# A change to a kernel

A Trainium2 kernel in raw Bass. Each change is traced through the code before it is run; then its result is given, and at the end why.

## The inputs

From the reference program:

~~~python
D_MODEL = 1024
BATCH = 1
SEQ = 256
DEPTH = 2
DEC_BATCH = 8
DEC_SEQ = 4
PAST_LEN = 2048
PAGE_SIZE = 128
CHUNK = 128
A_GROUPS = 8
A_GROUP_DIM = 128
D_A = A_GROUPS * A_GROUP_DIM
D_B = D_MODEL
CONV_W = 31
N_MEM = 256
M_HEADS = 4
M_HEAD_DIM = 256
D_M = M_HEADS * M_HEAD_DIM
PEER_HEADS = 8
PEER_KEY_DIM = 128
PEER_HALF = PEER_KEY_DIM // 2
N_KEYS = 128
N_EXPERTS = N_KEYS * N_KEYS
PEER_TOPK = 16
PEER_BLOCK = 256
EPS = 1e-6
SPLITS = [D_A, 2 * D_A, 2 * D_A + D_B, 2 * D_A + 2 * D_B, 2 * D_A + 2 * D_B + D_M,
          2 * D_A + 2 * D_B + D_M + D_MODEL, 2 * D_A + 2 * D_B + D_M + 2 * D_MODEL]
D_IN = 2 * D_A + 2 * D_B + D_M + 3 * D_MODEL
kernel_name = 'hybrid_sgu_conformer_peer_decoder_step'
_drawn_inputs = setup_inputs
def setup_inputs(seed: int = 0) -> dict:
    key = jax.random.key(seed)
    ks = iter(jax.random.split(key, 40))
    f32 = jnp.float32
    def nrm(shape, scale):
        return jax.random.normal(next(ks), shape, f32) * scale
    def gain(shape):
        return 1.0 + 0.05 * jax.random.normal(next(ks), shape, f32)
    return {
        'x_prompt': nrm((BATCH, SEQ, D_MODEL), 1.0),
        'x_sample': nrm((DEC_BATCH, DEC_SEQ, D_MODEL), 1.0),
        'mem_prompt': nrm((BATCH, N_MEM, D_MODEL), 1.0),
        'cache_mem_k': nrm((DEPTH, DEC_BATCH, N_MEM, M_HEADS, M_HEAD_DIM), 1.0),
        'cache_mem_v': nrm((DEPTH, DEC_BATCH, N_MEM, M_HEADS, M_HEAD_DIM), 1.0),
        'state_conv': nrm((DEPTH, DEC_BATCH, CONV_W - 1, D_B), 0.5),
        'norm_mix_g': gain((DEPTH, D_MODEL)),
        'w_in': nrm((DEPTH, D_MODEL, D_IN), D_MODEL ** -0.5),
        'a_ln_g': gain((DEPTH, D_A)),
        'a_ln_b': nrm((DEPTH, D_A), 0.02),
        'a_ws': nrm((DEPTH, A_GROUPS, CHUNK, CHUNK), 0.5 * CHUNK ** -0.5),
        'a_bs': gain((DEPTH, A_GROUPS, CHUNK)),
        'b_conv_w': nrm((DEPTH, CONV_W, D_B), CONV_W ** -0.5),
        'b_conv_b': nrm((DEPTH, D_B), 0.02),
        'b_ln_g': gain((DEPTH, D_B)),
        'b_ln_b': nrm((DEPTH, D_B), 0.02),
        'mem_norm_g': gain((DEPTH, D_MODEL)),
        'w_mem_k': nrm((DEPTH, D_MODEL, D_M), D_MODEL ** -0.5),
        'w_mem_v': nrm((DEPTH, D_MODEL, D_M), D_MODEL ** -0.5),
        'w_o_a': nrm((DEPTH, D_A, D_MODEL), D_A ** -0.5),
        'w_o_b': nrm((DEPTH, D_B, D_MODEL), D_B ** -0.5),
        'w_o_m': nrm((DEPTH, D_M, D_MODEL), D_M ** -0.5),
        'w_out': nrm((DEPTH, D_MODEL, D_MODEL), 0.5 * D_MODEL ** -0.5),
        'norm_ffn_g': gain((DEPTH, D_MODEL)),
        'peer_wq': nrm((DEPTH, D_MODEL, PEER_HEADS * PEER_KEY_DIM), D_MODEL ** -0.5),
        'peer_keys': nrm((DEPTH, PEER_HEADS, 2, N_KEYS, PEER_HALF), PEER_HALF ** -0.5),
        'peer_u': nrm((DEPTH, N_EXPERTS, D_MODEL), D_MODEL ** -0.5),
        'peer_v': nrm((DEPTH, N_EXPERTS, D_MODEL), (PEER_HEADS * PEER_TOPK) ** -0.5),
        'final_norm_g': gain((D_MODEL,)),
    }
def setup_inputs(seed=0):
    import zlib
    import numpy as np
    out = dict(_drawn_inputs(seed))
    spreads = {}
    factors = {'a_ln_b': 2.787,
     'a_bs': 4.172,
     'b_conv_b': 4.812,
     'b_ln_g': 3.731,
     'b_ln_b': 8.0,
     'norm_ffn_g': 3.812}
    for name, (base, spread) in spreads.items():
        noise = np.random.default_rng([zlib.crc32(name.encode()), seed]).standard_normal(out[name].shape)
        drawn = base * np.exp(spread * noise) if base else spread * noise
        out[name] = __import__('jax').numpy.asarray(drawn.astype(out[name].dtype))
    for name, factor in factors.items():
        out[name] = (out[name] * factor).astype(out[name].dtype)
    return out
~~~

## The kernel

This version passes the check below. Parts that the changes do not touch are left out, as marked.

~~~python
from contextlib import ExitStack
import numpy as np
import concourse.bass as bass
from concourse import mybir
F32 = mybir.dt.float32
U32 = mybir.dt.uint32
ALU = mybir.AluOpType
ACT = mybir.ActivationFunctionType
AX = mybir.AxisListType
P = 128
DEPTH = 2
D = 1024
KB = D // P
T_S = 32
NSEQ, DSEQ = 8, 4
TILES = 3
CONV_W = 31
PAST = CONV_W - 1
M = 256
HEADS, HD = 4, 256
EPS = 1e-6
PH, NK, TOPK = 8, 128, 16
NEXP = NK * NK
NEG = -3.0e38
PORTIONS = 2 * DEPTH
COLS = (P, P + T_S)
TB = ((0,), (1, 2))
GROUPS = (4, 5)
STEPS = (8, 10)
FIRST = [sum(STEPS[i % 2] for i in range(m)) for m in range(PORTIONS + 1)]
NSTEP = FIRST[PORTIONS]
PAIRS = 8
SLOTS = 5
SCORE_SLOTS = 10
GROUP = []
for _m in range(PORTIONS):
    _t = [(2, P, 0)] if _m % 2 else []
    _t += [(_m % 2, 32 * _j, 32 * _j) for _j in range(4)]
    GROUP += [(_m,) + _g for _g in _t]
def items(m):
    if m % 2 == 0:
        kinds = [("glu", 8), ("mk", 4), ("mv", 4), ("q", 4), ("va", 4), ("mg", 0, 8), ("ua", 4), ("mg", 8, 24),
                 ("out", 4), ("ffn", 1), ("wq", 4), ("keys", 1)]
    else:
        kinds = [("glu", 8), ("q", 4), ("ck", 8), ("va", 4), ("cv", 8), ("mg", 0, 8), ("ua", 4), ("mg", 8, 24),
                 ("out", 4), ("ffn", 1), ("wq", 4), ("keys", 1)]
    return [(m, k[0], i) for k in kinds for i in range(*k[1:])]
ITEMS = [it for m in range(PORTIONS) for it in items(m)]
ITEM = {it: n for n, it in enumerate(ITEMS)}
RING = 4
WKIND = [("glu", 8), ("mk", 4), ("mv", 4), ("q", 4), ("va", 4), ("ua", 4), ("mg", 24), ("out", 4), ("wq", 4)]
WROW = {}
# ... lines 53 to 55 left out
NW = len(WROW)
PER = dict(
    sq=(1, 2), ms=(1, 2), rt=(1, 2), xrow=(1, 2), pe_xt=(2, 3), xnt=(2, 3), head=(1, 1),
    pe_glu=(16, 16), sig=(8, 8), glu=(8, 8),
    memsq=(1, 0), pe_memsq=(1, 0), memvar=(1, 0), rt_mem=(1, 0), memn=(8, 0), pe_mk=(8, 0), kt=(8, 0), pe_mv=(8, 0), vm=(8, 0),
    pe_q=(8, 8), q=(8, 8), pe_s=(4, 4), nm=(4, 4), pexp=(4, 4), p=(4, 4), pe_pt=(4, 4), pt=(4, 4), pe_o=(4, 4), o=(4, 4),
    conv_s=(0, 1), seq_zero=(0, 1), qz=(0, 1), pe_sk=(0, 8), nm_s=(0, 1), pexp_s=(0, 1), p_s=(0, 1), pe_pts=(0, 1), pt_s=(0, 1),
    pz=(0, 1), pe_so=(0, 8), osel=(0, 1), pe_ot=(0, 1), o_s=(0, 1),
    pe_va=(4, 8), va=(4, 8), lnv=(1, 1), rt_ln=(1, 2), ln_norm=(1, 2), ln_g=(1, 2), ln_done=(1, 2),
    pe_ua=(8, 8), ua=(8, 8), ws_masked=(1, 2), pe_sgu=(8, 8), ya=(8, 8),
    conv=(1, 1), pe_csum=(1, 1), cd=(1, 1), csq=(1, 1), pe_csq=(1, 1), cvar=(1, 1), rt_c=(1, 1), cn=(1, 1), yb=(8, 8),
    pe_mg=(48, 48), gsig=(24, 24), mg=(24, 24), pe_out=(4, 8), xo=(4, 8),
    sq_f=(1, 2), ms_f=(1, 2), rt_f=(1, 2), xfrow=(1, 2), pe_xt2=(2, 3), xnt2=(2, 3),
    pe_wq=(8, 8), pq=(8, 8), pe_sc=STEPS, score=STEPS,
)
RUN = ("ids", "cmax", "gexp", "dots", "gel", "diag", "v_used", "xrep", "xadd")
def at(name, m, k):
    return sum(PER[name][i % 2] for i in range(m)) + k
def freed(m, kind, i):
    nt = len(TB[m % 2])
    name, k = {"glu": ("pe_glu", 2 * i + 2), "mk": ("pe_mk", 2 * i + 2), "mv": ("pe_mv", 2 * i + 2), "q": ("pe_q", 2 * i + 2),
               "ck": ("pe_sk", i + 1), "va": ("pe_va", nt * (i + 1)), "cv": ("pe_so", i + 1), "mg": ("pe_mg", 2 * i + 2),
               "ua": ("pe_ua", 2 * i + 2), "out": ("pe_out", nt * (i + 1)), "ffn": ("xfrow", nt), "wq": ("pe_wq", 2 * i + 2),
               "keys": ("pe_sc", STEPS[m % 2])}[kind]
    return name, at(name, m, k)
def parts(p):
    h = (3.6, 4.4)[p]
    out = [("tr", 6)] + [(f"glu{c}", h) for c in range(8)]
    if p == 0:
        out += [(f"mk{i}", 6.9) for i in range(4)] + [(f"mv{i}", 6.9) for i in range(4)]
    out += [(f"q{i}", h) for i in range(4)] + [(f"at{i}", 4) for i in range(8)]
    if p:
        out += [(f"sk{n}", 2.5) for n in range(8)]
    out += [(f"va{i}", (3.5, 6.9)[p]) for i in range(4)]
    if p:
        out += [("pts", 3)] + [(f"sv{n}", 2.5) for n in range(8)] + [("ot", 3)]
    out += [(f"mg{i}", h) for i in range(8)] + [(f"ua{i}", h) for i in range(4)] + [(f"sg{i}", 2.5) for i in range(4)]
    out += [(f"mg{i}", h) for i in (8, 9)] + [("csum", 4)] + [(f"mg{i}", h) for i in (10, 11, 12)] + [("csq", 5)]
    out += [(f"mg{i}", h) for i in range(13, 24)] + [(f"out{i}", (3.5, 6.9)[p]) for i in range(4)]
    out += [("tr2", 12)] + [(f"wq{i}", h) for i in range(4)] + [(f"sc{k}", 1) for k in range(STEPS[p])]
    return out
PLACE = []
for _p in range(2):
    _at, _place = 0.0, {}
    for _name, _cost in parts(_p):
        _place[_name] = _at
        _at += _cost
    _place["end"] = _at
    PLACE.append(_place)
LEAD, TAIL = 2, 14
def reach(m, u):
    last = PAIRS * STEPS[(m - 1) % 2] - TAIL
    return PLACE[m % 2]["end"] * (u - LEAD) / (last - LEAD) if u < last else 1e9
def stepper(work):
    head = [next(work, None)]
    def upto(limit):
        while head[0] is not None and head[0] <= limit:
            head[0] = next(work, None)
    return upto
def build(nc, x_in, consts_in, mem_in, cache_in, state_in, w_in, small_in, rows_in, ffn_in, fing_in, ws_in, wss_in, bs_in,
          keys_in, uv_in, y_out, memk_out, memv_out, convp_out, convs_out, vn_out):
    with ExitStack() as ctx:
        def sb(name, shape, dt=F32):
            return ctx.enter_context(nc.sbuf_tensor(name, shape, dt))
        def sem(name):
            return ctx.enter_context(nc.semaphore(name))
        S = {name: sem("s_" + name) for name in tuple(PER) + RUN}
        w_landed = [sem(f"w_landed{i}") for i in range(RING)]
        uv_landed = [sem(f"uv_landed{i}") for i in range(SLOTS)]
        x_landed = [sem(f"x_landed{t}") for t in range(TILES)]
        consts_landed, small_landed, rows_landed = sem("consts_landed"), sem("small_landed"), sem("rows_landed")
        mem_landed, state_landed, ws_landed, kv_landed = sem("mem_landed"), sem("state_landed"), sem("ws_landed"), sem("kv_landed")
        fing_landed, y_rows = sem("fing_landed"), sem("y_rows")
        kv_stored, conv_stored, vn_stored, y_stored = sem("kv_stored"), sem("conv_stored"), sem("vn_stored"), sem("y_stored")
        sq_y, ms_y, rt_y = sem("sq_y"), sem("ms_y"), sem("rt_y")
        uv_region = sb("uv", [P, 2 * SLOTS * 2 * D])
        uvbuf = [uv_region[:, 2 * D * i:2 * D * (i + 1)] for i in range(2 * SLOTS)]
        ring_region = sb("ring", [P, RING * 2 * D])
        ring = [ring_region[:, 2 * D * i:2 * D * (i + 1)] for i in range(RING)]
        x = sb("x", [P, TILES, D])
        consts = sb("consts", [P, 2 * P + 32 + 16])
        ident, ones = consts[:, 0:P], consts[:, P:2 * P]
        fold = consts[:, 2 * P:2 * P + 32]
        iota16 = consts[:, 2 * P + 32:2 * P + 48]
        small = sb("small", [P, KB * CONV_W + 5 * KB])
        wconv = small[:, 0:KB * CONV_W].rearrange("p (c w) -> p c w", c=KB)
        g_mix, g_mem, conv_b, bln_g, bln_b = (small[:, KB * (CONV_W + i):KB * (CONV_W + i + 1)] for i in range(5))
        bs8 = sb("bs8", [KB, P])
        def feature(name):
            return sb(name, [P, KB, COLS[1]])
        xnT, yMA, yB, merged = feature("xnT"), feature("yMA"), feature("yB"), feature("merged")
        merged_flat = merged[:, :, :].rearrange("p c t -> p (c t)")
        prob = [merged_flat[:, M * i:M * (i + 1)] for i in range(2)]
        probT = [merged_flat[:, M * (2 + i):M * (3 + i)] for i in range(2)]
        osel = merged_flat[:, 4 * M:5 * M]
        y_rows_buf = [yMA[:, :, :].rearrange("p c t -> p (c t)")[:, 0:D], yB[:, :, :].rearrange("p c t -> p (c t)")[:, 0:D],
                      merged_flat[0:T_S, 0:D]]
        rb_mem = merged_flat[:, 0:M]
        ext_p = sb("ext_p", [P, KB, PAST + P])
        ext_s_flat = sb("ext_s", [P, KB * NSEQ * (PAST + DSEQ)])[:, :]
        ext_s = ext_s_flat.rearrange("p (c n t) -> p c n t", c=KB, n=NSEQ)
# ... lines 157 to 182 left out
        def cut(n):
            taken[0] += n
            return pick[:, taken[0] - n:taken[0]]
        top_v, top_if, cand_v, ab_f, pick_k = cut(32), cut(32), cut(16), cut(32), cut(32)
        eid_f, gexp, gate, hid, gel = cut(16), cut(16), cut(32), cut(32), cut(32)
# ... lines 188 to 200 left out
        bank = [ctx.enter_context(nc.psum_tensor(f"bank{i}", [P, 512], F32)) for i in range(8)]
        vbank, B = bank[0:2], bank[2:8]
        block = ctx.enter_context(nc.Block())
        ROWS = (P, T_S)
        AT = (0, P)
        def landed(m, kind, i):
            n = ITEM[m, kind, i]
            return w_landed[n % RING], 16 * (n // RING + 1)
        def buf(m, kind, i):
            return ring[ITEM[m, kind, i] % RING]
        @block.sync
        def _(sp):
            def load(m, kind, i):
# ... lines 214 to 223 left out
                elif kind in ("ck", "cv"):
                    r = 2 * NSEQ * l + (NSEQ if kind == "cv" else 0) + i
                    sp.dma_start(to, cache_in[P * r:P * (r + 1), :]).then_inc(w_landed[n % RING], 16)
                else:
                    r = NW * l + WROW[kind, i]
                    sp.dma_start(to, w_in[P * r:P * (r + 1), :]).then_inc(w_landed[n % RING], 16)
# ... lines 230 to 291 left out
        def _(pool):
            def gather(t):
                s, k, b = t // PAIRS, t % PAIRS, t % SLOTS
                pool.wait_ge(S["ids"], s + 1)
                if t >= SLOTS:
                    pool.wait_ge(S["v_used"], t - SLOTS + 1)
                for i in range(2):
                    c = 16 * (s % 2) + 2 * k + i
                    nc.gpsimd.indirect_dma_start(
                        out=uvbuf[2 * b + i], out_offset=None, in_=uv_in,
                        in_offset=bass.IndirectOffsetOnAxis(ap=ids[:, c:c + 1], axis=0),
                    ).then_inc(uv_landed[b], 16)
            def mixing(m):
                l, p = m // 2, m % 2
                place = PLACE[p]
                yield place["tr"]
                if m:
                    pool.wait_ge(S["conv"], at("conv", m, 0))
                if p == 0:
                    if m:
                        pool.wait_ge(conv_stored, 32 * l)
                    nc.gpsimd.memset(ext_p[:, :, 0:PAST], 0.0).then_inc(S["head"], 1)
                else:
                    pool.wait_ge(S["glu"], at("glu", m, 0))
                    nc.gpsimd.tensor_copy(ext_p[:, :, 0:PAST], ext_p[:, :, P:P + PAST]).then_inc(S["head"], 1)
                if p:
                    yield place["at3"]
                    pool.wait_ge(S["conv_s"], at("conv_s", m, 1))
                    pool.wait_ge(conv_stored, 32 * (l + 1))
                    nc.gpsimd.memset(ext_s_flat[:, 0:256 * NSEQ], 0.0).then_inc(S["seq_zero"], 1)
                    pool.wait_ge(S["seq_zero"], at("seq_zero", m, 1))
                    pool.wait_ge(S["q"], at("q", m, 8))
                    nc.gpsimd.tensor_copy(seqz_own, yMA[:, :, P:P + T_S].rearrange("p b (n t) -> p n b t", n=NSEQ)).then_inc(S["qz"], 1)
                    yield place["pts"]
                    pool.wait_ge(S["pe_sk"], at("pe_sk", m, NSEQ))
                    pool.wait_ge(S["pt_s"], at("pt_s", m, 1))
                    nc.gpsimd.tensor_copy(seqz_own, probT[0].rearrange("p (b n t) -> p n b t", b=8, n=NSEQ)).then_inc(S["pz"], 1)
                yield place["mg0"]
                pool.wait_ge(rows_landed, 16 * (m + 1))
                for t in range(1 + p):
                    r = ROWS[t]
                    pool.wait_ge(S["ln_norm"], at("ln_norm", m, t + 1))
                    nc.gpsimd.tensor_tensor(vn[t], vn[t], a_ln_g[0:r], ALU.mult).then_inc(S["ln_g"], 1)
                    pool.wait_ge(S["ln_g"], at("ln_g", m, t + 1))
                    nc.gpsimd.tensor_tensor(vn[t], vn[t], a_ln_b[0:r], ALU.add).then_inc(S["ln_done"], 1)
                yield place["mg7"]
                pool.wait_ge(ws_landed, 48 * l + (48 if p else 16))
                nc.gpsimd.affine_select(out=wsT, in_=wsT, compare_op=ALU.is_ge, fill=0.0, base=0,
                                        pattern=[[0, KB], [1, P]], channel_multiplier=-1).then_inc(S["ws_masked"], 1)
                if p:
                    nc.gpsimd.affine_select(out=wsS, in_=wsS, compare_op=ALU.is_ge, fill=0.0, base=0,
                                            pattern=[[0, KB], [1, T_S]], channel_multiplier=-1).then_inc(S["ws_masked"], 1)
            stepper(mixing(0))(1e9)
            for t in range(SLOTS):
                gather(t)
            for m in range(PORTIONS):
                mix = stepper(mixing(m + 1)) if m + 1 < PORTIONS else None
                for u in range(PAIRS * STEPS[m % 2]):
                    t = PAIRS * FIRST[m] + u
                    if t + SLOTS < PAIRS * NSTEP:
                        gather(t + SLOTS)
                    if mix:
                        mix(reach(m + 1, u - 1))
        @block.scalar
        def _(act):
            def A(out, in_, func, name, bias=0.0, scale=1.0, accum=None):
                ins = nc.scalar.activation(out, in_, func, bias=bias, scale=scale, **({} if accum is None else {"accum_out": accum}))
                return ins.then_inc(S[name], 1)
            def mixing(m):
                l, p = m // 2, m % 2
                place, nt, tiles = PLACE[p], COLS[p], TB[p]
                yield place["tr"]
                if m:
                    act.wait_ge(S["pe_sc"], at("pe_sc", m, 0))
                for i, t in enumerate(tiles):
                    r = ROWS[i]
                    act.wait_ge(x_landed[t], 16)
                    if m >= 2:
                        act.wait_ge(S["xadd"], sum(GROUPS[j % 2] for j in range(m - 1)))
                    A(xr[i], x[0:r, t], ACT.Square, "sq", accum=ssq[0:r, t:t + 1])
                for i, t in enumerate(tiles):
                    r = ROWS[i]
                    act.wait_ge(S["ms"], at("ms", m, i + 1))
                    A(rt[0:r, t:t + 1], msq[0:r, t:t + 1], ACT.Sqrt, "rt")
                for c in range(KB):
                    yield place[f"glu{c}"]
                    act.wait_ge(S["pe_glu"], at("pe_glu", m, 2 * c + 1))
                    if c >= 2:
                        act.wait_ge(S["glu"], at("glu", m, c - 1))
                    A(sg[:, c % 2, 0:nt], B[c % 2][:, 0:nt], ACT.Sigmoid, "sig")
                    if p == 0 and c == 1:
                        act.wait_ge(mem_landed, 16 * (l + 1))
                        act.wait_ge(S["pe_xt"], at("pe_xt", m, 2))
                        A(kT, memT, ACT.Square, "memsq")
                    if p == 0 and c == 3:
                        act.wait_ge(S["memvar"], at("memvar", m, 1))
                        A(rb_mem, rb_mem, ACT.Sqrt, "rt_mem")
                if p == 0:
                    for b in range(KB):
                        if b % 2 == 0:
                            yield place[f"mk{b // 2}"]
                        act.wait_ge(S["pe_mk"], at("pe_mk", m, b + 1))
                        A(kT[:, b], B[4 + b % 2][:, 0:M], ACT.Copy, "kt")
                    for r in range(8):
                        if r % 2 == 0:
                            yield place[f"mv{r // 2}"]
# ... lines 398 to 404 left out
                def weigh(h):
                    act.wait_ge(S["nm"], at("nm", m, h + 1))
                    if h >= 2:
                        act.wait_ge(S["pe_pt"], at("pe_pt", m, h - 1))
                    A(prob[h % 2], B[2 + h % 2][:, 0:M], ACT.Exp, "pexp", bias=nmax[:, h % 2:h % 2 + 1], scale=HD ** -0.5,
                      accum=rsum[:, h % 2:h % 2 + 1])
                def turned(h):
                    act.wait_ge(S["pe_pt"], at("pe_pt", m, h + 1))
                    if h >= 2:
                        act.wait_ge(S["pe_o"], at("pe_o", m, h - 1))
                    A(probT[h % 2], B[0][:, 0:M], ACT.Copy, "pt")
                def mixed(h):
                    act.wait_ge(S["pe_o"], at("pe_o", m, h + 1))
                    A(yMA[:, 2 * h:2 * h + 2, 0:P], B[4 + h % 2][:, 0:256].rearrange("p (c t) -> p c t", c=2), ACT.Copy, "o")
# ... lines 419 to 455 left out
                if p:
# ... lines 457 to 465 left out
                    A(yMA[:, :, P:P + T_S].rearrange("p (h d) t -> p h d t", h=HEADS),
                      B[0][:, 0:256].rearrange("p (d h t) -> p h d t", d=2, h=HEADS), ACT.Copy, "o_s")
                def gates(first, last):
                    for c in range(first, last):
                        yield place[f"mg{c}"]
                        act.wait_ge(S["pe_mg"], at("pe_mg", m, 2 * c + 1))
                        if c >= 2:
                            act.wait_ge(S["mg"], at("mg", m, c - 1))
                        A(sg[:, c % 2, 0:nt], B[c % 2][:, 0:nt], ACT.Sigmoid, "gsig")
# ... lines 475 to 502 left out
                    act.wait_ge(S["ms_f"], at("ms_f", m, i + 1))
                    A(rt[0:r, t:t + 1], msq[0:r, t:t + 1], ACT.Sqrt, "rt_f")
                yield place["tr2"]
                for i in range(2):
                    act.wait_ge(S["pe_xt2"], at("pe_xt2", m, i + 1))
                    A(xnT[:, 4 * i:4 * i + 4, 0:P], B[i][:, :].rearrange("p (k t) -> p k t", k=4), ACT.Copy, "xnt2")
                if p:
                    act.wait_ge(S["pe_xt2"], at("pe_xt2", m, 3))
                    A(xnT[:, :, P:P + T_S], B[2][:, 0:256].rearrange("p (k t) -> p k t", k=8), ACT.Copy, "xnt2")
                for h in range(PH):
                    if h % 2 == 0:
                        yield place[f"wq{h // 2}"]
                    act.wait_ge(S["pe_wq"], at("pe_wq", m, h + 1))
                    A(pqT[:, h, 0:nt], B[4 + h % 2][:, 0:nt], ACT.Copy, "pq")
                for k in range(STEPS[p]):
                    yield place[f"sc{k}"]
                    s = FIRST[m] + k
                    act.wait_ge(S["pe_sc"], at("pe_sc", m, k + 1))
                    if s >= SCORE_SLOTS:
                        act.wait_ge(S["cmax"], s - SCORE_SLOTS + 1)
                    A(scores[:, s % SCORE_SLOTS], B[2 + k % 2][:, 0:256], ACT.Copy, "score")
            def repeat_rows(gg, i):
                m, t, _, r0 = GROUP[gg]
                if i == 0:
                    act.wait_ge(S["xfrow"], at("xfrow", m + 1, 0))
                    if gg >= 2:
                        act.wait_ge(S["dots"], 2 * PAIRS * (gg - 1))
                ins = nc.scalar.activation(xrep[gg % 2][32 * i:32 * (i + 1), :], xnf[1 if t == 2 else 0][r0:r0 + 32], ACT.Copy)
                if i == 3:
                    ins.then_inc(S["xrep"], 1)
            def gate_exp(s):
                act.wait_ge(S["cmax"], s + 1)
                A(gexp, cand_v, ACT.Exp, "gexp", bias=ncmax, accum=gsum)
            def final(t, j):
                r = T_S if t == 2 else P
                act.wait_ge(S["pe_sc"], at("pe_sc", PORTIONS, 0))
                act.wait_ge(S["xadd"], (sum(GROUPS[i % 2] for i in range(PORTIONS - 1)), sum(GROUPS[i % 2] for i in range(PORTIONS - 1)) + 1,
                                        len(GROUP))[j])
                nc.scalar.activation(y_rows_buf[t], x[0:r, t], ACT.Square, accum_out=ssq[0:r, t:t + 1]).then_inc(sq_y, 1)
                act.wait_ge(ms_y, j + 1)
                nc.scalar.activation(rt[0:r, t:t + 1], msq[0:r, t:t + 1], ACT.Sqrt).then_inc(rt_y, 1)
            act.wait_ge(consts_landed, 16)
            stepper(mixing(0))(1e9)
            for i in range(4):
                repeat_rows(0, i)
            gate_exp(0)
            for m in range(PORTIONS):
                mix = stepper(mixing(m + 1)) if m + 1 < PORTIONS else None
                for u in range(PAIRS * STEPS[m % 2]):
                    t = PAIRS * FIRST[m] + u
                    s, k = t // PAIRS, t % PAIRS
                    act.wait_ge(S["dots"], t + 1)
                    c = 16 * (s % 2) + 2 * k
                    A(gel[:, c:c + 2], hid[:, c:c + 2], ACT.Gelu, "gel")
                    if k == 2 and s + 1 < NSTEP:
                        gate_exp(s + 1)
                    if s % 2 == 0 and k >= 4 and s // 2 + 1 < len(GROUP):
                        repeat_rows(s // 2 + 1, k - 4)
                    if mix:
                        mix(reach(m + 1, u - 1))
                    if m == PORTIONS - 1 and u == 20:
                        final(0, 0)
                    if m == PORTIONS - 1 and u == 24:
                        final(2, 1)
            final(1, 2)
        @block.vector
        def _(dve):
            V = nc.vector
            def mixing(m):
                l, p = m // 2, m % 2
                place, nt, tiles = PLACE[p], COLS[p], TB[p]
                def convolve(c0, taps):
                    for w in taps:
                        dve.drain()
                        for c in range(c0, c0 + 4):
                            if w == 0:
                                V.tensor_scalar(yB[:, c, 0:P], ext_p[:, c, 0:P], wconv[:, c, 0:1], conv_b[:, c:c + 1], ALU.mult, ALU.add)
                            else:
                                ins = V.scalar_tensor_tensor(out=yB[:, c, 0:P], in0=ext_p[:, c, w:w + P], scalar=wconv[:, c, w:w + 1],
                                                             in1=yB[:, c, 0:P], op0=ALU.mult, op1=ALU.add)
                            if w == CONV_W - 1 and c == KB - 1:
                                ins.then_inc(S["conv"], 1)
                def sample_taps(taps):
                    ys = yB[:, :, P:P + T_S].rearrange("p c (n t) -> p c n t", n=NSEQ)
                    for w in taps:
                        dve.drain()
                        wide = wconv[:, :, w:w + 1].unsqueeze(3).to_broadcast([P, KB, NSEQ, DSEQ])
                        V.tensor_tensor(tmp_s[:, :, :, :], ext_s[:, :, :, w:w + DSEQ], wide, ALU.mult)
                        dve.drain()
                        if w == 0:
                            ins = V.tensor_tensor(ys, tmp_s[:, :, :, :], conv_b.unsqueeze(2).unsqueeze(3).to_broadcast([P, KB, NSEQ, DSEQ]), ALU.add)
                        else:
                            ins = V.tensor_tensor(ys, tmp_s[:, :, :, :], ys, ALU.add)
                        if w == CONV_W - 1:
                            ins.then_inc(S["conv_s"], 1)
                done = [0]
                def conv(n):
                    for _ in range(n):
                        if done[0] < 2 * CONV_W:
                            convolve(4 * (done[0] // CONV_W), (done[0] % CONV_W,))
                            done[0] += 1
# ... lines 604 to 623 left out
                for c in range(KB):
                    yield place[f"glu{c}"]
                    if c == 0:
                        dve.wait_ge(S["head"], at("head", m, 1))
                        if p:
                            dve.wait_ge(state_landed, 16 * (l + 1))
                        else:
                            dve.wait_ge(conv_stored, 32 * l)
                    dve.wait_ge(S["pe_glu"], at("pe_glu", m, 2 * c + 2))
# ... lines 633 to 649 left out
                if p == 0:
# ... lines 651 to 656 left out
                    for i in range(4):
                        yield place[f"q{i}"]
                        conv(2)
                else:
                    for i in range(4):
                        yield place[f"q{i}"]
                        sample_taps(range(5 * i, 5 * i + 5))
                def att_max(h):
                    j = h % 2
                    dve.wait_ge(S["pe_s"], at("pe_s", m, h + 1))
                    V.tensor_reduce(rmax[:, j:j + 1], B[2 + j][:, 0:M], AX.X, ALU.max)
                    dve.drain()
                    V.tensor_scalar(nmax[:, j:j + 1], rmax[:, j:j + 1], -HD ** -0.5, None, ALU.mult).then_inc(S["nm"], 1)
                def att_norm(h):
                    j = h % 2
                    dve.wait_ge(S["pexp"], at("pexp", m, h + 1))
                    V.reciprocal(rinv[:, j:j + 1], rsum[:, j:j + 1])
                    dve.drain()
                    V.tensor_scalar(prob[j], prob[j], rinv[:, j:j + 1], None, ALU.mult).then_inc(S["p"], 1)
                def beside(i):
                    if p == 0:
                        conv(2)
                    elif i < 2:
                        sample_taps(range(20 + 6 * i, min(CONV_W, 26 + 6 * i)))
                    else:
                        conv(2)
                yield place["at0"]
# ... lines 684 to 735 left out
                if p:
                    for n in range(NSEQ):
                        yield place[f"sv{n}"]
                        conv(1)
                def gated(first, last, taps):
                    for c in range(first, last):
                        yield place[f"mg{c}"]
                        dve.wait_ge(S["pe_mg"], at("pe_mg", m, 2 * c + 2))
                        dve.wait_ge(S["gsig"], at("gsig", m, c + 1))
                        gate_c, out = sg[:, c % 2, 0:nt], merged[:, c % KB, 0:nt]
                        if c < KB:
                            V.tensor_tensor(out, gate_c, B[2 + c % 2][:, 0:nt], ALU.mult).then_inc(S["mg"], 1)
                        else:
                            V.tensor_tensor(gate_c, gate_c, B[2 + c % 2][:, 0:nt], ALU.mult)
                            dve.drain()
# ... lines 751 to 790 left out
                for i, t in enumerate(tiles):
# ... lines 792 to 795 left out
                    V.scalar_tensor_tensor(out=xnf[i], in0=x[0:r, t], scalar=rstd[0:r, t:t + 1], in1=buf(m, "ffn", 0)[0:r, 0:D],
                                           op0=ALU.mult, op1=ALU.mult).then_inc(S["xfrow"], 1)
                yield place["end"]
            def top16(vals, idx, src, scratch):
                V.max(vals[:, 0:8], src)
                dve.drain()
                V.max_index(idx[:, 0:8], vals[:, 0:8], src)
                V.match_replace(scratch, vals[:, 0:8], src, NEG)
                dve.drain()
                V.max(vals[:, 8:16], scratch)
                dve.drain()
                V.max_index(idx[:, 8:16], vals[:, 8:16], scratch)
            def pick_half(s, half):
                if half == 0:
                    m = next(i for i in range(PORTIONS) if s < FIRST[i + 1])
                    dve.wait_ge(S["score"], at("score", m, s - FIRST[m] + 1))
                    dve.drain()
                top16(top_v[:, 16 * half:16 * half + 16], top_i[:, 16 * half:16 * half + 16],
                      scores[:, s % SCORE_SLOTS, NK * half:NK * (half + 1)], rest[:, NK * half:NK * (half + 1)])
            def pick_pairs():
                dve.drain()
                V.tensor_tensor(cand.rearrange("p (a b) -> p a b", a=16), top_v[:, 0:16].unsqueeze(2).to_broadcast([P, 16, 16]),
                                top_v[:, 16:32].unsqueeze(1).to_broadcast([P, 16, 16]), ALU.add)
                V.tensor_copy(top_if, top_i)
                dve.drain()
                top16(cand_v, cand_i, cand, rest)
                dve.drain()
                V.tensor_scalar(ncmax, cand_v[:, 0:1], -1.0, None, ALU.mult).then_inc(S["cmax"], 1)
# ... lines 824 to 842 left out
            def gates(s):
                dve.wait_ge(S["gexp"], s + 1)
                V.reciprocal(grec, gsum)
                dve.drain()
                V.tensor_scalar(gate[:, 16 * (s % 2):16 * (s % 2) + 16], gexp, grec, None, ALU.mult)
                dve.drain()
            def dots(t):
                s, k, b = t // PAIRS, t % PAIRS, t % SLOTS
                gg = s // 2
                if k == 0 and s % 2 == 0:
                    dve.wait_ge(S["xrep"], gg + 1)
                dve.wait_ge(uv_landed[b], 32 * (t // SLOTS + 1))
                for i in range(2):
                    c = 16 * (s % 2) + 2 * k + i
                    u = uvbuf[2 * b + i][:, 0:D]
                    ins = V.tensor_tensor_reduce(out=u, in0=u, in1=xrep[gg % 2][:, :], scale=1.0, scalar=0.0,
                                                 op0=ALU.mult, op1=ALU.add, accum_out=hid[:, c:c + 1])
                ins.then_inc(S["dots"], 1)
            def diags(t):
                s, k = t // PAIRS, t % PAIRS
                dve.wait_ge(S["gel"], t + 1)
                if t >= 4:
                    dve.wait_ge(S["v_used"], t - 3)
                for i in range(2):
                    c = 16 * (s % 2) + 2 * k + i
                    ins = V.tensor_scalar(diag[:, t % 4, i], fold, gel[:, c:c + 1], gate[:, c:c + 1], ALU.mult, ALU.mult)
                ins.then_inc(S["diag"], 1)
            def add_group(gg):
                m, t, _, r0 = GROUP[gg]
                dve.wait_ge(S["v_used"], 2 * PAIRS * (gg + 1))
                for n in range(2):
                    xs = x[r0:r0 + 32, t, 512 * n:512 * (n + 1)]
                    ins = V.tensor_tensor(xs, xs, vbank[gg % 2][32 * n:32 * (n + 1), :], ALU.add)
                ins.then_inc(S["xadd"], 1)
            def final(t, j):
                r = T_S if t == 2 else P
                dve.wait_ge(sq_y, j + 1)
                V.tensor_scalar(msq[0:r, t:t + 1], ssq[0:r, t:t + 1], 1.0 / D, EPS, ALU.mult, ALU.add).then_inc(ms_y, 1)
                dve.wait_ge(rt_y, j + 1)
                V.reciprocal(rstd[0:r, t:t + 1], rt[0:r, t:t + 1])
                dve.drain()
                dve.wait_ge(fing_landed, 16)
                V.scalar_tensor_tensor(out=y_rows_buf[t], in0=x[0:r, t], scalar=rstd[0:r, t:t + 1], in1=fing[0:r],
                                       op0=ALU.mult, op1=ALU.mult).then_inc(y_rows, 1)
            def layer(s):
                return next(i for i in range(PORTIONS) if s < FIRST[i + 1]) // 2
            dve.wait_ge(consts_landed, 16)
            stepper(mixing(0))(1e9)
            pick_half(0, 0)
            pick_half(0, 1)
            pick_pairs()
            pick_experts(0, 0)
            gates(0)
            pick_half(1, 0)
            for m in range(PORTIONS):
                mix = stepper(mixing(m + 1)) if m + 1 < PORTIONS else None
                for u in range(PAIRS * STEPS[m % 2]):
                    t = PAIRS * FIRST[m] + u
                    s, k = t // PAIRS, t % PAIRS
                    dots(t)
                    if k == 0 and s + 1 < NSTEP:
                        pick_half(s + 1, 1)
                    elif k == 1 and s + 1 < NSTEP:
                        pick_pairs()
                    elif k == 2 and s + 1 < NSTEP:
                        pick_experts(s + 1, layer(s + 1))
                    elif k == 4 and s + 1 < NSTEP:
                        gates(s + 1)
                    elif k == 7 and s + 2 < NSTEP:
                        pick_half(s + 2, 0)
                    elif mix:
                        mix(reach(m + 1, u - 1))
                    diags(t)
                    if k == 1 and s % 2 == 0 and s:
                        add_group(s // 2 - 1)
                    if mix:
                        mix(reach(m + 1, u - 1))
                    if m == PORTIONS - 1 and u == 20:
                        final(0, 0)
                    if m == PORTIONS - 1 and u == 24:
                        final(2, 1)
            add_group(len(GROUP) - 1)
            final(1, 2)
        @block.tensor
        def _(pe):
            MM = nc.tensor.matmul
            def weights(m, kind, i):
                pe.wait_ge(*landed(m, kind, i))
                return buf(m, kind, i).rearrange("p (k c) -> p k c", k=KB)
            def down(out, w, b, rhs):
                for k in range(KB):
                    ins = MM(out, w[:, k, P * b:P * (b + 1)], rhs(k), start=k == 0, stop=k == KB - 1)
                return ins
            def across(out, lhs, w):
                for k in range(KB):
                    ins = MM(out, lhs(k), w[:, k, :], start=k == 0, stop=k == KB - 1)
                return ins
            def transposes(rows, rows_s, name, m, ready):
                p = m % 2
                pe.wait_ge(S[ready], at(ready, m, 1))
                for i in range(2):
                    for k in range(4):
                        ins = nc.tensor.transpose(B[i][:, P * k:P * (k + 1)], rows[:, P * (4 * i + k):P * (4 * i + k + 1)], ident)
                    ins.then_inc(S[name], 1)
                if p:
                    pe.wait_ge(S[ready], at(ready, m, 2))
                    for k in range(KB):
                        ins = nc.tensor.transpose(B[2][:, T_S * k:T_S * (k + 1)], rows_s[:, P * k:P * (k + 1)], ident[0:T_S, 0:T_S])
                    ins.then_inc(S[name], 1)
            def mixing(m):
                l, p = m // 2, m % 2
                place, nt, tiles = PLACE[p], COLS[p], TB[p]
                def tokens(k):
                    return xnT[:, k, 0:nt]
                def side(t):
                    return slice(AT[t], AT[t] + ROWS[t])
                yield place["tr"]
                if m:
# ... lines 961 to 978 left out
                if p == 0:
# ... lines 980 to 988 left out
                    for i in range(4):
                        yield place[f"mv{i}"]
                        w = weights(m, "mv", i)
                        for r in (2 * i, 2 * i + 1):
                            if r < 2:
                                pe.wait_ge(S["sig"], at("sig", m, 8))
                            else:
                                pe.wait_ge(S["vm"], at("vm", m, r - 1))
                            a = P * (r % 2)
# ... lines 998 to 1007 left out
                def att_scores(h):
                    if h == 0:
                        pe.wait_ge(S["q"], at("q", m, 8))
                        pe.wait_ge(S["glu"], at("glu", m, 8))
                        if p:
                            pe.wait_ge(kv_landed, 32 * (l + 1))
                    if h >= 2:
                        pe.wait_ge(S["pexp"], at("pexp", m, h - 1))
                    for d in range(2):
                        ins = MM(B[2 + h % 2][:, 0:M], yMA[:, 2 * h + d, 0:P], kT[:, 2 * h + d], start=d == 0, stop=d == 1)
                    ins.then_inc(S["pe_s"], 1)
                def att_turn(h):
                    pe.wait_ge(S["p"], at("p", m, h + 1))
                    if h:
                        pe.wait_ge(S["pt"], at("pt", m, h))
                    elif p:
                        pe.wait_ge(S["sig"], at("sig", m, 8))
                    else:
                        pe.wait_ge(S["vm"], at("vm", m, 8))
                    for i in range(2):
                        ins = nc.tensor.transpose(B[0][:, P * i:P * (i + 1)], prob[h % 2][:, P * i:P * (i + 1)], ident)
                    ins.then_inc(S["pe_pt"], 1)
                def att_out(h):
                    pe.wait_ge(S["pt"], at("pt", m, h + 1))
                    if h >= 2:
                        pe.wait_ge(S["o"], at("o", m, h - 1))
                    for d in range(2):
                        for i in range(2):
                            a = HD * h + P * d
                            ins = MM(B[4 + h % 2][:, P * d:P * (d + 1)], vmem[:, i, a:a + P], probT[h % 2][:, P * i:P * (i + 1)],
                                     start=i == 0, stop=i == 1)
                    ins.then_inc(S["pe_o"], 1)
# ... lines 1040 to 1079 left out
                if p:
# ... lines 1081 to 1101 left out
                    ins.then_inc(S["pe_ot"], 1)
                def gated(first, last, branch):
                    for c in range(first, last):
                        yield place[f"mg{c}"]
                        w = weights(m, "mg", c)
# ... lines 1107 to 1166 left out
                    if i == 0:
                        pe.wait_ge(S["mg"], at("mg", m, 24))
                    if i >= 2:
                        pe.wait_ge(S["xo"], at("xo", m, (1 + p) * (i - 1)))
                    for t in range(1 + p):
                        across(B[2 + 2 * t + i % 2][0:ROWS[t], 0:256], lambda k: merged[:, k, side(t)], w).then_inc(S["pe_out"], 1)
                yield place["tr2"]
                pe.wait_ge(S["xo"], at("xo", m, 4 * (1 + p)))
                transposes(xnf[0], xnf[1], "pe_xt2", m, "xfrow")
                for i in range(4):
                    yield place[f"wq{i}"]
                    if i == 0:
                        pe.wait_ge(S["xnt2"], at("xnt2", m, 2 + p))
                    w = weights(m, "wq", i)
                    for h in (2 * i, 2 * i + 1):
                        if h >= 2:
                            pe.wait_ge(S["pq"], at("pq", m, h - 1))
                        down(B[4 + h % 2][:, 0:nt], w, h % 2, tokens).then_inc(S["pe_wq"], 1)
                keys = buf(m, "keys", 0).rearrange("p (h n) -> p h n", h=PH)
                for k in range(STEPS[p]):
                    yield place[f"sc{k}"]
                    if k == 0:
                        pe.wait_ge(*landed(m, "keys", 0))
                        pe.wait_ge(S["pq"], at("pq", m, PH))
                    if k >= 2:
                        pe.wait_ge(S["score"], at("score", m, k - 1))
                    a = GROUP[(FIRST[m] + k) // 2][2]
                    for i in range(4):
                        h = 4 * (k % 2) + i
                        ins = MM(B[2 + k % 2][32 * i:32 * (i + 1), 0:256], pqT[:, h, a:a + 32], keys[:, h], start=True, stop=True)
                    ins.then_inc(S["pe_sc"], 1)
            def values(t):
                s, k, b = t // PAIRS, t % PAIRS, t % SLOTS
                gg = s // 2
                first, last = s % 2 == 0 and k == 0, s % 2 == 1 and k == PAIRS - 1
                if first and gg >= 2:
                    pe.wait_ge(S["xadd"], gg - 1)
                pe.wait_ge(S["diag"], t + 1)
                pe.wait_ge(uv_landed[b], 32 * (t // SLOTS + 1))
                for i in range(2):
                    for n in range(2):
                        ins = MM(vbank[gg % 2][32 * n:32 * (n + 1), :], diag[:, t % 4, i], uvbuf[2 * b + i][:, D + 512 * n:D + 512 * (n + 1)],
                                 start=first and i == 0, stop=last and i == 1)
                ins.then_inc(S["v_used"], 1)
            pe.wait_ge(consts_landed, 16)
            stepper(mixing(0))(1e9)
            for m in range(PORTIONS):
                mix = stepper(mixing(m + 1)) if m + 1 < PORTIONS else None
                for u in range(PAIRS * STEPS[m % 2]):
                    values(PAIRS * FIRST[m] + u)
                    if mix:
                        mix(reach(m + 1, u))
def kernel(**inputs):
    import concourse.bacc as bacc
    from concourse.bass_utils import run_bass_kernel_spmd
    I = {k: np.asarray(v) for k, v in inputs.items()}
    L = DEPTH
    def cols(w):
        return w.reshape(KB, P, -1).transpose(1, 0, 2)
    xs = I["x_sample"].reshape(T_S, D)
    x_rows = np.stack([I["x_prompt"][0, :P], I["x_prompt"][0, P:], np.concatenate([xs] * 4)], axis=1)
    consts = np.concatenate([np.eye(P), np.ones((P, P)), np.tile(np.eye(32), (4, 1)), np.tile(np.arange(16), (P, 1))], axis=1).astype(np.float32)
    memT = cols(np.ascontiguousarray(I["mem_prompt"][0].T)).reshape(P, -1)
    ck = I["cache_mem_k"].reshape(L, NSEQ, M, HEADS, 2, P).transpose(0, 1, 5, 3, 4, 2).reshape(L, NSEQ, P, -1)
    cv = I["cache_mem_v"].reshape(L, NSEQ, 2, P, D).transpose(0, 1, 3, 2, 4).reshape(L, NSEQ, P, -1)
    cache = np.concatenate([ck, cv], axis=1)
    st = I["state_conv"].reshape(L, NSEQ, PAST, KB, P).transpose(0, 4, 3, 1, 2)
    state = np.concatenate([st, np.zeros(st.shape[:-1] + (DSEQ,), st.dtype)], axis=-1)
    wl = []
    for l in range(L):
        w = cols(I["w_in"][l])
        part = [w[:, :, D * i:D * (i + 1)] for i in range(8)]
        def blocks(a, b):
            return [np.concatenate([a[:, :, P * c:P * (c + 1)], b[:, :, P * c:P * (c + 1)]], axis=2) for c in range(KB)]
        def quarters(a):
            return [a[:, :, 256 * i:256 * (i + 1)] for i in range(4)]
        tiles = blocks(part[3], part[2])
        tiles += quarters(cols(I["w_mem_k"][l])) + quarters(cols(I["w_mem_v"][l])) + quarters(part[4]) + quarters(part[1]) + quarters(part[0])
        for g, name in ((part[7], "w_o_m"), (part[5], "w_o_a"), (part[6], "w_o_b")):
            tiles += blocks(g, cols(I[name][l]))
        tiles += quarters(cols(I["w_out"][l])) + quarters(cols(I["peer_wq"][l]))
        wl.append(np.stack(tiles))
    wall = np.stack(wl)
    def chan(a):
        return a.reshape(L, KB, P).transpose(0, 2, 1)
    wc = I["b_conv_w"].reshape(L, CONV_W, KB, P).transpose(0, 3, 2, 1).reshape(L, P, -1)
    small = np.concatenate([wc] + [chan(I[n]) for n in ("norm_mix_g", "mem_norm_g", "b_conv_b", "b_ln_g", "b_ln_b")], axis=2)
    rows = np.concatenate([I["a_ln_g"], I["a_ln_b"]], axis=1)
    rows = np.broadcast_to(rows[:, None], (L, P, 2 * D))
    ffn = np.broadcast_to(I["norm_ffn_g"][:, None], (L, P, D))
    fing = np.broadcast_to(I["final_norm_g"][None], (P, D))
    ws = I["a_ws"].transpose(0, 3, 1, 2)
    wss = np.zeros((L, NSEQ, DSEQ, KB, NSEQ, DSEQ), ws.dtype)
    for n in range(NSEQ):
        wss[:, n, :, :, n, :] = ws[:, :DSEQ, :, :DSEQ]
    kt = I["peer_keys"].transpose(0, 2, 4, 1, 3)
    keys = np.zeros((L, 2, 64, PH, 2, NK), kt.dtype)
# ... lines 1264 to 1278 left out
    args = {k: nc.dram_tensor(k, a.shape, mybir.dt.from_np(a.dtype), kind="ExternalInput").ap() for k, a in arrays.items()}
    args.update({k: nc.dram_tensor(k, s, F32, kind="ExternalOutput").ap() for k, s in outs.items()})
# ... lines 1281 to 1289 left out
    vn = r["vn_out"].reshape(L, NSEQ, DSEQ, D)
    return tuple(np.ascontiguousarray(a) for a in (y_prompt, y_sample, mk, mvv, cp, cs, vn))
~~~

## The check

Each version is built for the chip and then run in the instruction-level simulator with its race detector on. The run must end, and the outputs must be finite and agree with the reference within bounds. A version can fail by a data race, a semaphore race, a deadlock, NaN or inf, wrong values, a read of memory that it has not written, or a refusal by the build. The simulator fills memory that was never written with NaN and refuses most reads of bytes that still belong to an earlier tile. The race detector takes semaphore waits and drains, with what follows from them, as order. Queue order serves between TensorE's matmuls and transposes, except in the row-tile case below; on another engine it does not order a compute instruction's write after an earlier compute instruction's read, whatever the distance. It also counts as data races, when nothing orders them, two engines on one PSUM bank and 32-partition quadrant, reads included; two matmuls from different row tiles of one tiling mode into one bank and quadrant; and two Pool instructions in which different Q7 cores both read or both write the same 16 partitions, the cores being counted from each operand's start partition. A wait on an engine's compute instruction covers its earlier compute instructions. Most reads of SBUF or PSUM bytes last written under another tensor's name are refused, padding included.

## Change 1, to the kernel above

~~~diff
--- before.py
+++ after.py
@@ -103,9 +103,11 @@
     _place["end"] = _at
     PLACE.append(_place)
 LEAD, TAIL = 2, 14
+HEAD = 3
 def reach(m, u):
     last = PAIRS * STEPS[(m - 1) % 2] - TAIL
-    return PLACE[m % 2]["end"] * (u - LEAD) / (last - LEAD) if u < last else 1e9
+    first = -1 - HEAD if m == 1 else LEAD
+    return PLACE[m % 2]["end"] * (u - first) / (last - first) if u < last else 1e9
 def stepper(work):
     head = [next(work, None)]
     def upto(limit):
@@ -548,6 +550,8 @@
             gate_exp(0)
             for m in range(PORTIONS):
                 mix = stepper(mixing(m + 1)) if m + 1 < PORTIONS else None
+                if m == 0:
+                    mix(reach(1, -1))
                 for u in range(PAIRS * STEPS[m % 2]):
                     t = PAIRS * FIRST[m] + u
                     s, k = t // PAIRS, t % PAIRS
@@ -896,6 +900,8 @@
             pick_half(1, 0)
             for m in range(PORTIONS):
                 mix = stepper(mixing(m + 1)) if m + 1 < PORTIONS else None
+                if m == 0:
+                    mix(reach(1, -1))
                 for u in range(PAIRS * STEPS[m % 2]):
                     t = PAIRS * FIRST[m] + u
                     s, k = t // PAIRS, t % PAIRS
@@ -1212,6 +1218,8 @@
             stepper(mixing(0))(1e9)
             for m in range(PORTIONS):
                 mix = stepper(mixing(m + 1)) if m + 1 < PORTIONS else None
+                if m == 0:
+                    mix(reach(1, -1))
                 for u in range(PAIRS * STEPS[m % 2]):
                     values(PAIRS * FIRST[m] + u)
                     if mix:
~~~

### Trace

1. The hunks in order.
   - `HEAD = 3`, and `reach` takes `first = -1 - HEAD` for `m == 1`. This alters the pacing of portion 1 on Pool, Act, DVE and PE.
   - Scalar: `mix(reach(1, -1))` after `gate_exp(0)`, before the `u` loop of `m == 0`.
   - Vector: the same call after `pick_half(1, 0)`, before `dots(0)`.
   - Tensor: the same call before `values(0)`.
   - The Pool block has no hunk; it sees only the new `reach`. No buffer, bank, shape or semaphore is added.

2. The new numbers. For `m = 1`, `last = 8*8 - 14 = 50` and `first = -4`, so `reach(1,u) = end*(u+4)/54`.
   - Summing `parts(1)`: tr 6, glu 35.2, q 17.6, at 32, sk 20, va 27.6, pts 3, sv 20, ot 3, mg0-7 35.2, ua 17.6, sg 10, mg8-9 8.8, csum 4, mg10-12 13.2, csq 5, mg13-23 48.4, out 27.6, tr2 12, wq 17.6, sc 10. The end is 373.8.
   - `reach(1,-1) = 373.8*3/54 = 20.8`. Places: tr 0, glu0 6, glu1 10.4, glu2 14.8, glu3 19.2, glu4 23.6.
   - `upto` resumes the generator while the place is at most 20.8, so the head call issues the bodies of tr and glu0 to glu3.
   - A middle trip, `u = 20`, gives 373.8*24/54 = 166.1; `u = 49` gives 366.9, and from `u = 50` the value is 1e9. The tail stays bounded as before. Other portions keep `first = LEAD`.

3. Scalar head. tr waits `pe_sc` at 8 (portion 0's scores) and `x_landed` of tiles 1 and 2; `m >= 2` is false, so there is no `xadd` wait. The scores come from `stepper(mixing(0))(1e9)` on PE, already issued. glu0 then waits `pe_glu` 17. Does Act block something that this needs? `gate_exp(0)` precedes the head, and `gel` of pair 0 follows it. Act therefore depends on PE and DVE finishing their portions of the head.

4. Vector head. The glu0 body is printed: `if c == 0: dve.wait_ge(S["head"], at("head", m, 1))`. With `head=(1, 1)` and `m = 1` the value is 1 + 1 = 2. The first increment is Pool's memset in `mixing(0)`. The second is `nc.gpsimd.tensor_copy(ext_p[:, :, 0:PAST], ...).then_inc(S["head"], 1)` in the tr body of Pool's `mixing(1)`. DVE must pass this before `dots(0)` and `diags(0)`, which are issued after the head.

5. When does Pool issue that copy? After `mixing(0)` it issues `gather(0)` to `gather(4)`. At `m = 0, u = 0` it runs `gather(t + SLOTS)`, that is `gather(5)`, before `mix(reach(m + 1, u - 1))`. The mix call does carry limit 20.8 and would issue tr, but it comes second. `gather(5)` has `t >= SLOTS`, so `pool.wait_ge(S["v_used"], 5 - 5 + 1)` asks for 1. That wait stands in Pool's own stream ahead of the copy.

6. Who brings `v_used` to 1? Only `values(0)` on PE, through `ins.then_inc(S["v_used"], 1)`. It waits `pe.wait_ge(S["diag"], t + 1)`, that is `diag` at 1. `diag` is raised only in `diags(t)` on DVE, first for `t = 0`, after the DVE head.
   - The circle: DVE glu0 waits `head` 2, Pool's copy; Pool waits `v_used` 1 at `gather(5)`; PE `values(0)` waits `diag` 1; `diags(0)` sits behind DVE's glu0.
   - `head` and `v_used` have no other printed increment sites.

7. Was the circle open before? With `LEAD = 2`, Pool reached tr at `u = 3`, after `gather(8)` and so after `v_used` 4. DVE reached glu0 only when 373.8*(u'-2)/48 was at least 6, so `u' = 3`, in the mix call after `diags(4)` (at `k == 4` the `elif` takes `gates`). `diags(0)` to `diags(3)` had been issued, so `values(3)` could run. The hoist removes exactly that lead on DVE.

8. Could a left-out line break the circle? The tr body of DVE and the glu bodies of PE are left out, but they can only add waits ahead of these; the four links are all in printed code. PE's head sitting before `values(0)` adds further dependence: its glu2 and glu3 would need drained banks from Act and DVE, which are stuck too.

9. Data hazards: the head reorders portion 1 only against pair work of portion 0, with the same waits inside each body. `vbank` is banks 0 and 1 of the eight, while the head's printed Act reads use `B`, banks 2 to 7. No conflict shows in printed lines, though `xr` is allocated in unseen ones.

10. Weighing: the four-engine circle is met on every schedule, before the first value matmul. The forecast is a hang, with Pool at `gather(5)` and DVE at `head` 2.

Verdict before the run: it deadlocks (chance of passing: 3 in 100).

### Result

The version deadlocked.

~~~text
DeadlockException: Deadlock detected!
simulate(): machine quiescent with 38 timeline(s) still parked — deadlock:
  Core 0: DVE waits for PL, PL waits for PE, PE waits for DVE.
  Core 0: DVE is stuck at I-5482 (EventSemaphore, just before kernel.py:639): s_head (Sem106) is 1 and must be >= 2. PL I-706 (TensorCopy, kernel.py:318) would add 1, but comes 5 instructions after I-699, where PL is stuck; 2 more instructions would add
~~~

## Trying a fix

Step 6 found this circle: DVE stands at `s_head` 1 of 2; PL I-706, the `ext_p` copy, follows I-699, likely `gather(5)`. The message is cut after "would add". Pool needs the head call that the other three engines received, before its loop.

~~~diff
--- before.py
+++ after.py
@@ -349,4 +349,6 @@
             for m in range(PORTIONS):
                 mix = stepper(mixing(m + 1)) if m + 1 < PORTIONS else None
+                if m == 0:
+                    mix(reach(1, -1))
                 for u in range(PAIRS * STEPS[m % 2]):
                     t = PAIRS * FIRST[m] + u
~~~

The copy now waits only `conv` 1 and `glu` 8, both from portion 0, so `head` reaches 2 before `gather(5)`. No count changes. The tightest new pacing is Pool's `pts` at 138.4: `reach(1, 16)` is 138.44, so Pool issues it in trip 17, the trip in which PE reaches `sv0`. Left-out waits of SP and PE remain the risk, a modest one. Chance of passing: 84 in 100.

The patched version passed the check.

The passing run confirms that the circle is gone and that no second fault that the check can see stood behind it; the patched version was not run on a chip. The patch cures the fault and gives up no part of the change: the hoist stays on Act, DVE and PE, and Pool joins it. "The tightest new pacing" is a guess at left-out lines, since PE's wait for `pz` is not printed.

## Why change 1 failed

The rule comes from the code: a wait blocks what follows it on its engine, so Pool's copy must stand ahead of any gather whose `v_used` depends on `diags` that DVE has queued behind its wait for `head`. Before the change, pacing kept DVE's glu0 behind `diags(4)`, while the copy needed only `v_used` 4. The Trainium skill's page on debugging hangs names unsatisfiable semaphore waits as a cause, so a chip would hang (not run).

The trace in hindsight. Steps 4 to 6 decided it: `head` 2 on DVE, `gather(5)` before the copy on Pool, `diags(0)` behind DVE's head.

Step 10 is false in "four-engine circle": the engines are three, DVE, Pool and PE; Act is no link in it.

Step 8's remark that PE's glu2 and glu3 "would need drained banks from Act and DVE" rests on left-out lines. The printed part of the message does not say where PE is parked, so it stays open whether PE had reached `values(0)` or stood earlier, in its own head; either way it waits for DVE. The patched version shows that the head's other waits, PE's included, can be met once Pool's copy is issued in time.

To carry over. When work of a later phase is hoisted ahead of a loop on some engines, check each engine that supplies its semaphores: an engine not hoisted may first meet a wait, here a slot-reuse wait, that depends on work now queued behind the hoisted part.
